# A change to a kernel

A Trainium2 kernel in raw Bass. Each change is traced through the code before it is run; then its result is given, and at the end why.

## The inputs

From the reference program:

~~~python
D_MODEL = 1024
BATCH = 1
SEQ = 512
DEPTH = 2
GRID_W = 64
CTX_LEN = 256
NORM_EPS = 1e-6
HEAD_DIM = D_MODEL // 16
GLA_HEADS = 4
GLA_DV = HEAD_DIM
GLA_DK = HEAD_DIM // 2
GLA_GATE_RANK = 16
GLA_TAU = 16.0
GLA_CHUNK = 64
NAT_HEADS = 4
NAT_DH = HEAD_DIM
NAT_WIN_R = 8
NAT_WIN_C = 16
DIFF_HEADS = 4
DIFF_DH = HEAD_DIM
Q_BLOCK = 128
ROPE_BASE = 10000.0
PEER_HEADS = 8
PEER_NKEYS = 128
PEER_EXPERTS = PEER_NKEYS * PEER_NKEYS
PEER_QDIM = 128
PEER_HALF = PEER_QDIM // 2
PEER_TOPK = 16
PEER_TOKEN_BLOCK = 128
GLA_WIDTH = GLA_HEADS * GLA_DV
NAT_WIDTH = NAT_HEADS * NAT_DH
DIFF_WIDTH = DIFF_HEADS * 2 * DIFF_DH
MIX_WIDTH = GLA_WIDTH + NAT_WIDTH + DIFF_WIDTH
PROJ_SIZES = (GLA_HEADS * GLA_DK, GLA_HEADS * GLA_DK, GLA_WIDTH, GLA_WIDTH, GLA_GATE_RANK, GLA_GATE_RANK,
              NAT_WIDTH, NAT_WIDTH, NAT_WIDTH, DIFF_WIDTH, DIFF_WIDTH, DIFF_WIDTH)
PROJ_WIDTH = sum(PROJ_SIZES)
kernel_name = "hybrid_gla_natten_diffattn_peer_dit"
def setup_inputs(seed: int = 0) -> dict:
    key = jax.random.key(seed)
    ks = jax.random.split(key, 21)
    D = D_MODEL
    def nrm(k, shape, s):
        return jax.random.normal(k, shape, jnp.float32) * s
    return {
        "x": nrm(ks[0], (BATCH, SEQ, D), 1.0),
        "c": nrm(ks[1], (BATCH, D), 1.0),
        "ctx": nrm(ks[2], (BATCH, CTX_LEN, D), 1.0),
        "c_ctx": nrm(ks[3], (D,), 1.0),
        "ada_w": nrm(ks[4], (DEPTH, D, 6 * D), 0.5 * D ** -0.5),
        "ada_b": nrm(ks[5], (DEPTH, 6 * D), 0.01),
        "norm1_g": 1.0 + nrm(ks[6], (DEPTH, D), 0.02),
        "norm2_g": 1.0 + nrm(ks[7], (DEPTH, D), 0.02),
        "w_in": nrm(ks[8], (DEPTH, D, PROJ_WIDTH), D ** -0.5),
        "gla_gate_up": nrm(ks[9], (DEPTH, 2, GLA_GATE_RANK, GLA_HEADS * GLA_DK), GLA_GATE_RANK ** -0.5),
        "gla_gate_b": 1.0 + nrm(ks[10], (DEPTH, 2, GLA_HEADS * GLA_DK), 0.1),
        "gla_norm_g": 1.0 + nrm(ks[11], (DEPTH, GLA_WIDTH), 0.02),
        "nat_rpb": nrm(ks[12], (DEPTH, NAT_HEADS, 2 * NAT_WIN_R - 1, 2 * NAT_WIN_C - 1), 0.1),
        "diff_lambda": nrm(ks[13], (DEPTH, 4, DIFF_DH), 0.1),
        "diff_norm_g": 1.0 + nrm(ks[14], (DEPTH, DIFF_WIDTH), 0.02),
        "w_out": nrm(ks[15], (DEPTH, MIX_WIDTH, D), MIX_WIDTH ** -0.5),
        "peer_wq": nrm(ks[16], (DEPTH, D, PEER_HEADS * PEER_QDIM), D ** -0.5),
        "peer_subkeys": nrm(ks[17], (DEPTH, 2, PEER_NKEYS, PEER_HALF), PEER_HALF ** -0.5),
        "peer_u": nrm(ks[18], (DEPTH, PEER_EXPERTS, D), D ** -0.5),
        "peer_v": nrm(ks[19], (DEPTH, PEER_EXPERTS, D), PEER_HEADS ** -0.5),
        "final_g": 1.0 + nrm(ks[20], (D,), 0.02),
    }
def setup_inputs(seed=0):
    import zlib
    import numpy as np
    out = dict(_drawn_inputs(seed))
    spreads = {}
    factors = {'ada_b': 3.184,
     'norm1_g': 5.821,
     'norm2_g': 15.387,
     'gla_gate_b': 5.074,
     'gla_norm_g': 8.0,
     'nat_rpb': 8.0,
     'diff_lambda': 5.866,
     'diff_norm_g': 37.867,
     'final_g': 8.747}
    for name, (base, spread) in spreads.items():
        noise = np.random.default_rng([zlib.crc32(name.encode()), seed]).standard_normal(out[name].shape)
        drawn = base * np.exp(spread * noise) if base else spread * noise
        out[name] = jnp.asarray(drawn.astype(out[name].dtype))
    for name, factor in factors.items():
        out[name] = (out[name] * factor).astype(out[name].dtype)
    return out
~~~

## The kernel

This version passes the check below. Parts that the changes do not touch are left out, as marked.

~~~python
from contextlib import ExitStack
from math import exp as _exp
import numpy as np
import concourse.bass as bass
from concourse import mybir
ALU = mybir.AluOpType
ACT = mybir.ActivationFunctionType
F32 = mybir.dt.float32
U8 = mybir.dt.uint8
U32 = mybir.dt.uint32
AX_X = mybir.AxisListType.X
P = 128
D = 1024
KD = D // P
DEPTH = 2
HIDDEN = 4
# ... lines 17 to 21 left out
EPS = 1e-6
# ... lines 23 to 32 left out
PH, TOPK, NKEYS = 8, 16, 128
SLOTS = PH * TOPK
# ... lines 35 to 39 left out
RING = 8
# ... lines 41 to 70 left out
        self.nc, self.name, self.sems, self.gathers, self.stack = nc, name, [], [], ExitStack()
# ... lines 72 to 109 left out
        self.eng, self.sem, self.count = eng, sem, 0
# ... lines 111 to 120 left out
def row_bcast(ap, n=P):
    return bass.AP(ap.tensor, ap.offset, [[0, n]] + [list(x) for x in ap.ap][-1:])
# ... lines 123 to 126 left out
        mm = nc.tensor.matmul(acc[32 * strip:32 * strip + 2], m.silu[:, :, k], w[:, 512 * strip:512 * strip + 512],
                              start=k == 0, stop=k == KD - 1)
# ... lines 129 to 142 left out
        spread = st.ps("spread", [P, 4, 512])
        cond = st.sb("cond", [2 * KD, P])
        silu_rows = st.sb("silurows", [2 * KD, P])
        rows = st.sb("rows", [P, 512])
        junk = HT[:].rearrange("p k n -> p (k n)")[:, 0:D]
        acc = st.ps("acc", [P, 512])
# ... lines 149 to 152 left out
        silu_ready, used, added, squared = st.sem("silu"), st.sem("used"), st.sem("added"), st.sem("squared")
# ... lines 154 to 231 left out
def mod_row(m, l, ctx, which):
    return m.mods[l].rearrange("s (w d) -> s w d", w=6)[ctx, which]
def norm_modulate(nc, m, l, gain, which, t0, t1, HT, st, block, ht, rows_of, H=None, after=None, ready=False):
    sc, sh, g, junk = rows_of[:, 0:2], rows_of[:, 2:4], rows_of[:, 4], rows_of[:, 5]
    stat = st.sb("stat", [P, 4, NT])
# ... lines 237 to 239 left out
    rows, ssq, mean, root, inv = (st.sem(x) for x in ("mod_rows", "ssq", "mean", "root", "inv"))
    coef, hs, hb, trs, shifts = (st.sem(x) for x in ("coef", "hscaled", "h", "htr", "shifts"))
    ev0, ev1 = ht
    tiles = list(range(t0, t1))
# ... lines 244 to 325 left out
        acc = st.ps("acc", [P, BANKS, 512])
# ... lines 327 to 331 left out
            mod = st.ps("mod", [P, 512])
# ... lines 333 to 457 left out
        m.X = sb("X", [P, NT, D])
# ... lines 459 to 468 left out
        m.ug = [ctx.enter_context(nc.semaphore(f"u_rows{i}")) for i in range(RING)]
        m.vg = [ctx.enter_context(nc.semaphore(f"v_rows{i}")) for i in range(RING)]
# ... lines 471 to 475 left out
def layer(nc, m, l, stop, out):
    t0 = CT if l == DEPTH - 1 else 0
    with nc.sbuf_tensor(f"Y{l}", [P, NT, D], F32) as Y:
        with nc.sbuf_tensor(f"PR{l}", [P, NT, PROJ], F32) as PR:
            with nc.sbuf_tensor(f"HT{l}", [P, KD, TOK], F32) as HT, nc.sbuf_tensor(f"W{l}", [P, PROJ_RING, KD, 512], F32) as w:
# ... lines 481 to 502 left out
def gla(nc, m, l, PR, Y):
# ... lines 504 to 506 left out
    with ExitStack() as ctx:
        def sb(name, shape):
            return ctx.enter_context(nc.sbuf_tensor(f"gla{l}_{name}", shape, F32))
        QT, KT = sb("QT", [P, TOK]), sb("KT", [P, TOK])
        B = sb("B", [P, 2, NT, P + 1])
        QW = sb("QW", [P, 2, TOK])
        S = sb("S", [P, 2, NT, 256])
# ... lines 514 to 522 left out
        U = st.sb("U", [P, 2, 256])
        tr = st.ps("tr", [P, 2, 512])
        Z = st.ps("Z", [P, 2, 1024])
        acc = st.ps("acc", [P, 2, 512])
# ... lines 527 to 643 left out
def gla_scores(nc, m, l, t0, PR, Y, QT, KT, B, QW, S, orders):
    tiles = [(d, t) for d in range(2) for t in range(t0, NT)]
    n_dir = NT - t0
    BANKS = 6
    OPERANDS_AT, EVACUATE_AT = 1, 3
    with Stage(nc, f"glascore{l}") as st:
# ... lines 650 to 653 left out
        A = st.sb("A", [P, 2, HEADS, P])
        levels = A[:].rearrange("p b h i -> p (b h) i")
        sc = st.ps("sc", [P, BANKS, 512])
        O = st.ps("O", [P, 2, 512])
# ... lines 658 to 804 left out
def attention(nc, m, l, PR, Y, kind):
# ... lines 806 to 813 left out
    units = [(t, h) for t in range(tq, NT) for h in range(HEADS)]
# ... lines 815 to 818 left out
    with Stage(nc, f"{kind}{l}") as st:
        QT, KT = st.sb("QT", [P, CQ, 2, TOK]), st.sb("KT", [P, CQ, TOK])
        E = st.sb("E", [P, 2, maps, TOK])
        AT = st.sb("AT", [P, 2, TOK])
        stat = st.sb("stat", [P, 3, 16])
        S = st.ps("S", [P, 2, 1024])
        tr = st.ps("tr", [P, 2, 512])
        O = st.ps("O", [P, 2, 512])
        names = ("prep", "evq", "evk", "scores", "negs", "exps", "sums", "chain", "probs", "trs", "eva", "evb", "outs",
                 "oev")
        prep, evq, evk, scores, negs, exps, sums, chain, probs, trs, eva, evb, outs, oev = (st.sem(x) for x in names)
# ... lines 830 to 1101 left out
        for half in range(2):
# ... lines 1103 to 1106 left out
def search(nc, dve, link, s, sems, ps, n):
# ... lines 1108 to 1111 left out
    for half in range(2):
# ... lines 1113 to 1116 left out
    for half in range(2):
# ... lines 1118 to 1122 left out
    for half in range(2):
# ... lines 1124 to 1127 left out
    for half in range(2):
        nc.vector.max_index(idx[:, half, 8:16], val[:, half, 8:16], s.rest[:, half])
    cand = s.cand[:, 0:PAIRS]
    for first, last, width, at in ((0, WIDE, TOPK, 0), (WIDE, TOPK, WIDE, WIDE * TOPK)):
        rows = last - first
# ... lines 1133 to 1187 left out
    for half in range(2):
# ... lines 1189 to 1219 left out
def retrieve(nc, dve, link, s, sems, ps, l, j, place):
    for h in range(PH):
        yield from search(nc, dve, link, s, sems, ps, PH * j + h)
    shift_scores(nc, s, sems)
    yield from split_places(nc, link, s, 0, PH)
    for first in (0, PH // 2):
        yield from choose(nc, link, s, sems, l, place, first)
    yield from soften(nc, dve, link, s, sems, j, place)
# ... lines 1228 to 1235 left out
def softmax_exp(nc, act, s, sems, j):
    act.wait_ge(sems.shifted, j + 1)
    nc.scalar.activation(s.soft[:], s.soft[:], ACT.Exp).then_inc(sems.soft, 1)
def search_sems(st):
    sems = Model()
    sems.queries, sems.keyed, sems.searched, sems.shifted, sems.soft, sems.chosen, sems.gated, sems.chain = (
        st.sem(x) for x in ("queries", "keyed", "searched", "shifted", "soft", "chosen", "gated", "chain"))
    return sems
def experts(nc, m, l, t0, Y, out):
    tiles = list(range(NT - HIDDEN, NT)) + list(range(CT, NT - HIDDEN)) + list(range(t0, CT))
    T = len(tiles)
    n_heads = T * HEADS
    rstat = m.rstat
    GROUPS, GROUP = 32, 4
    RGROUPS = RING // GROUP
    u_rows, v_rows = (m.a[n].rearrange("l e d -> (l e) d") for n in ("peer_u", "peer_v"))
# ... lines 1252 to 1270 stand in the diff
        s = Model()
        s.U, s.V = st.sb("U", [P, RING, D]), st.sb("V", [P, RING, D])
        w_out, wq = s.U, s.V
        s.H = Y
        s.QT = st.sb("QT", [P, NT, PH, P])
        rows = s.QT[:, 1:NT].rearrange("p t h n -> p t (h n)")
        n_s = len(norm_streams)
        g, sc, sh = rows[:, 0], rows[:, 1:1 + n_s], rows[:, 1 + n_s:1 + 2 * n_s]
        lent = st.sb("lent", [P, KD * TOK])
        HT = lent[:].rearrange("p (k n) -> p k n", n=TOK)
        s.spread, s.part_out = lent[:, 0:P * 32], lent[:, P * 32:P * 32 + D]
        s.G = st.sb("G", [P, 2, D])
# ... lines 1283 to 1285 left out
        s.rows = st.sb("adarows", [2, 2 * CW])
        half_out = st.sb("half", [P, 2, 512])
        gain, s.sub = st.sb("gain", [P, 512]), st.sb("sub", [P, NKEYS])
        stat = st.sb("stat", [P, 3, NT])
# ... lines 1290 to 1295 left out
        s.soft, s.sums = st.sb("soft", [P, SLOTS]), st.sb("sums", [P, 2, PH])
        s.chosen, s.expert, s.gate = st.sb("chosen", [P, 2, SLOTS]), st.sb("expert", [P, 2, SLOTS], U32), st.sb("gate", [P, 2, SLOTS])
        s.turned = st.sb("turned", [P, 2, P], U32)
        s.dots, s.gelu, s.w = st.sb("dots", [P, 2, SLOTS]), st.sb("gelu", [P, SLOTS]), st.sb("w", [P, SLOTS])
        s.iota = m.iota
        acc = st.ps("acc", [P, 2, 2, 512])
        ps = st.ps("keys", [P, 2, 512])
        tr = st.ps("tr", [P, 512])
        mod = st.ps("mod", [P, 512])
        out_acc, turn = acc[:, 0], acc[:, 1]
        sems = search_sems(st)
        ug, vg = m.ug, m.vg
# ... lines 1308 to 1313 left out
        squared, mean, root, hs, qprods, qev, subbed = (st.sem(x) for x in (
            "squared", "mean", "root", "h", "qprods", "qev", "subbed"))
        dots, gelus, weights, sums, scaled, zeroed, gates = (st.sem(x) for x in (
            "dots", "gelus", "weights", "vsums", "scaled", "zeroed", "gates"))
        xdone, next_rows, next_shift, next_coef, next_sq, next_mean, next_root, next_hs = (st.sem(x) for x in (
            "xdone", "nextrows", "nextshift", "nextcoef", "nextsq", "nextmean", "nextroot", "nexth"))
        next_turns, next_ht, next_prods, next_ev = (st.sem(x) for x in ("nextturns", "nextht", "nextprods", "nextev"))
        next_win, next_stored = [st.sem(f"nextw{b}") for b in range(2)], [st.sem(f"nextst{b}") for b in range(4)]
        etr, wtr, turned, spread = (st.sem(x) for x in ("etr", "wtr", "turned", "spread"))
        held_h = st.sem("heldh")
        adas, rows_in, modded, added, stored = (st.sem(x) for x in ("adas", "rowsin", "modded", "added", "stored"))
# ... lines 1325 to 1333 left out
        next_sc, next_sh = (s.QT[:, x].rearrange("p h n -> p (h n)") for x in (4, 5))
        next_g = lent[:, P * 32 + D:P * 32 + 2 * D]
        next_h = Y[:, 0]
        next_HT = Y[:, NT - HIDDEN:NT].rearrange("p t d -> p (t d)").rearrange("p (k n) -> p k n", k=KD)
        next_out = half_out[:].rearrange("p a (b n) -> p (a b) n", b=2)
        WIDTHS = [240] * 12 + [PROJ - 12 * 240]
        ROWS_AT = 4 * (T - 1)
        units = [(c, i) for c in range(2) for i in range(HIDDEN - 1)] + [(c, HIDDEN - 1) for c in range(2)]
# ... lines 1342 to 1356 stand in the diff
        QUERIES = 4 + PH
        def query_banks(i):
            return [tr[:], mod[:]] if i == 0 else [acc[:, 0, 0], acc[:, 0, 1]]
        def wide_columns(x):
            if len(wide) == 2:
                return x[:, wide[0][0] * P:wide[0][0] * P + 2 * P].rearrange("p (b n) -> p b n", b=1)
            return x.rearrange("p (b n) -> p b n", n=2 * P)[:, 0:3:2]
        def wide_bank(h, b):
# ... lines 1365 to 1433 stand in the diff
                sp.dma_start(gain[:], row_bcast(m.a["diff_norm_g"][l])).then_inc(gains, 16)
                sp.dma_start(sub_rows, m.a["peer_subkeys"][l].rearrange("s n d -> n s d")).then_inc(key_in, 16)
                for half, sem in ((0, w_in), (1, w_in2)):
                    cols = slice(512 * half, 512 * half + 512)
                    sp.dma_start(w_out[:, :, cols], m.a["w_out"][l].rearrange("(k p) n -> p k n", p=P)[:, :, cols]).then_inc(sem, 16)
                for x in range(2):
                    sp.dma_start(gate_row[:, x], row_bcast(mod_row(m, l, 1 - x, 2))).then_inc(gate_in, 16)
                sp.dma_start(g, row_bcast(m.a["norm2_g"][l])).then_inc(coef_in, 16)
                for x, stream in enumerate(norm_streams):
                    sp.dma_start(sc[:, x], row_bcast(mod_row(m, l, 1 - stream, 4))).then_inc(coef_in, 16)
                for x, stream in enumerate(norm_streams):
                    sp.dma_start(sh[:, x], row_bcast(mod_row(m, l, 1 - stream, 3))).then_inc(shift_in, 16)
# ... lines 1446 to 1449 left out
                for stream in streams:
                    sp.dma_start(s.G[:, stream], row_bcast(mod_row(m, l, stream, 5))).then_inc(gates, 16)
                if not more:
                    sp.wait_ge(qprods, QUERIES)
                    sp.dma_start(final_g, row_bcast(m.a["final_g"])).then_inc(final_in, 16)
                    for i, t in enumerate(tiles):
                        sp.wait_ge(next_hs, i + 1)
                        sp.dma_start(out[0, (t - CT) * P:(t - CT + 1) * P], Y[:, t]).then_inc(final_out, 16)
                    sp.wait_ge(final_out, 16 * T)
                if more:
                    sp.wait_ge(prods, 2 * T)
                    w, b = m.ada_w[l + 1].rearrange("(k p) n -> p k n", p=P), m.ada_b[l + 1:l + 2]
                    for i in range(CHUNKS):
                        if i:
                            sp.wait_ge(modded, i)
                        sp.dma_start(s.ada, w[:, :, i * CW:(i + 1) * CW]).then_inc(adas, 16)
                        if i % 2 == 0:
                            if i:
                                sp.wait_ge(stored, 16 * (i // 2))
                            if i == ROWS_AT:
                                sp.wait_ge(sems.searched, PH * T)
                                sp.dma_start(next_g, row_bcast(m.a["norm1_g"][l + 1])).then_inc(next_rows, 16)
                                sp.dma_start(next_sc, row_bcast(mod_row(m, l + 1, 0, 1))).then_inc(next_rows, 16)
                                sp.dma_start(next_sh, row_bcast(mod_row(m, l + 1, 0, 0))).then_inc(next_shift, 16)
                            for row in range(2):
                                sp.dma_start(s.rows[row:row + 1], b[:, i * CW:(i + 2) * CW]).then_inc(rows_in, 16)
                        else:
                            sp.wait_ge(added, i // 2 + 1)
                            sp.dma_start(m.mods[l + 1][:, (i - 1) * CW:(i + 1) * CW], s.rows[:]).then_inc(stored, 16)
                    sp.wait_ge(stored, 16 * (CHUNKS // 2))
                sp.wait_ge(gates, 16 * len(streams))
            @block.scalar
            def _(act):
                def evacuate(kind, i):
                    act.wait_ge(turns, place[kind, i] + 1)
                    nc.scalar.activation(turned_into(kind, i)[:, 0:4], turn[:, 0].rearrange("p (k n) -> p k n", n=P),
                                         ACT.Copy).then_inc(ev0, 1)
                def square(i):
                    act.wait_ge(added1, 2 * i + 2)
                    nc.scalar.activation(Y[:, tiles[i]], m.X[:, tiles[i]], ACT.Square, accum_out=stat[:, 0, i:i + 1]).then_inc(squared, 1)
                def square_root(i):
                    act.wait_ge(mean, i + 1)
                    nc.scalar.activation(stat[:, 2, i:i + 1], stat[:, 1, i:i + 1], ACT.Sqrt).then_inc(root, 1)
                def queries(i):
                    for b, bank in enumerate(query_banks(i)):
                        act.wait_ge(qprods, 2 * i + b + 1)
# ... lines 1496 to 1502 stand in the diff
                evacuate("y", 1)
                square(0)
# ... lines 1505 to 1530 left out
                def next_square(i):
                    act.wait_ge(xdone, i + 1)
                    if i:
                        act.wait_ge(next_sq, i)
                    nc.scalar.activation(half_out[:].rearrange("p a n -> p (a n)"), m.X[:, tiles[i]], ACT.Square,
                                         accum_out=stat[:, 0, i:i + 1]).then_inc(next_sq, 1)
# ... lines 1537 to 1544 left out
                def next_unit(u):
# ... lines 1546 to 1549 left out
                    else:
                        act.wait_ge(next_sq, HIDDEN)
                    nc.scalar.activation(next_out[:, u % 4, 0:WIDTHS[c]], ps[:, u % 2, 0:WIDTHS[c]], ACT.Copy).then_inc(next_ev, 1)
# ... lines 1553 to 1557 left out
                zero = m.iota[:, 0:1]
                nc.scalar.activation(s.spread, stretch(zero, P * 32), ACT.Copy).then_inc(zeroed, 1)
# ... lines 1560 to 1567 stand in the diff
                        act.wait_ge(wtr, j)
                        act.wait_ge(zeroed, 1)
                        act.wait_ge(sums, GROUPS * (j - 1))
                        for c in range(GROUP):
# ... lines 1572 to 1589 stand in the diff
                        load_chunk(1)
                        for i in range(HIDDEN - 1):
                            next_square(i)
# ... lines 1593 to 1595 left out
                        next_square(HIDDEN - 1)
                        for i in range(2, HIDDEN - 1):
                            next_square_root(i)
                            next_turned(i)
                        next_square_root(HIDDEN - 1)
                        for u in range(BEFORE):
# ... lines 1602 to 1610 left out
            def _(pe):
                def transposes(kind, i):
# ... lines 1613 to 1618 left out
                    for k in range(KD):
                        if kind == "y" and k == KD // 2:
                            pe.wait_ge(normed, i + 1)
                        mm = nc.tensor.transpose(turn[:, k // 4, (k % 4) * P:(k % 4 + 1) * P],
                                                 Y[:, tiles[i], k * P:(k + 1) * P], m.ident)
                    mm.then_inc(turns, 1)
                def project_out(i, half):
# ... lines 1626 to 1632 left out
                    for k in range(KD):
                        mm = nc.tensor.matmul(out_acc[:, half], turn_out[:, i % 2, k], w_out[:, k, half * 512:(half + 1) * 512],
                                              start=k == 0, stop=k == KD - 1)
                    mm.then_inc(prods, 1)
                def queries(i, banks=(0, 1)):
# ... lines 1638 to 1642 left out
                    for b, bank in enumerate(query_banks(i)):
# ... lines 1644 to 1647 left out
                        for c in range(4):
                            h = 4 * b + c
                            for k in range(KD):
                                mm = nc.tensor.matmul(bank[:, c * P:(c + 1) * P], wq[:, k, h * P:(h + 1) * P],
                                                      HT[:, k, tiles[i] * P:(tiles[i] + 1) * P], start=k == 0, stop=k == KD - 1)
                        mm.then_inc(qprods, 1)
                def wide_queries(h):
                    pe.wait_ge(qev, 3 + h)
                    for k in range(KD):
                        mm = nc.tensor.matmul(acc[:, 0, h % 2, 0:len(wide) * P].rearrange("p (b n) -> p b n", n=2 * P),
# ... lines 1658 to 1660 left out
                def scores(i, step):
                    if step % 2 == 0:
                        pe.wait_ge(qev, 2 * i + 1 + step // 2 if i < 2 else 4 + 4 * (step // 2 + 1))
                    key_scores(nc, pe, s, sems, ps, 4 * i + step, s.QT[:, i])
# ... lines 1665 to 1695 left out
                def next_turn(i):
# ... lines 1697 to 1703 left out
                    for k in range(KD):
                        mm = nc.tensor.transpose(ps[:, k // 4, (k % 4) * P:(k % 4 + 1) * P], next_h[:, k * P:(k + 1) * P], m.ident)
                    mm.then_inc(next_turns, 1)
                def next_product(u):
                    c, i = units[u]
                    if u == 0:
                        pe.wait_ge(next_ht, 2 * (HIDDEN - 1))
                    elif u == EARLY_UNITS:
                        pe.wait_ge(next_ht, 2 * HIDDEN)
                    if i == 0:
                        pe.wait_ge(next_win[c % 2], 16 * (c // 2 + 1))
                    if u >= 2:
                        pe.wait_ge(next_ev, u - 1)
                    for k in range(KD):
                        mm = nc.tensor.matmul(ps[:, u % 2, 0:WIDTHS[c]], next_HT[:, k, i * P:(i + 1) * P],
                                              next_w[:, c % 2, k, 0:WIDTHS[c]], start=k == 0, stop=k == KD - 1)
                    mm.then_inc(next_prods, 1)
                def modulation(i):
                    pe.wait_ge(adas, 16 * (i + 1))
                    if i >= 2 and i % 2 == 0:
                        pe.wait_ge(added, i // 2)
                    for k in range(KD):
                        mm = nc.tensor.matmul(mod[0:2, i % 2 * CW:i % 2 * CW + CW], m.silu[:, :, k], s.ada[:, k],
                                              start=k == 0, stop=k == KD - 1)
                    mm.then_inc(modded, 1)
                def turn_experts(j):
                    pe.wait_ge(sems.chosen, 2 * j + 2)
                    if j:
                        pe.wait_ge(spread, j)
                    nc.tensor.transpose(tr[:, 0:P], s.chosen[:, j % 2], m.ident).then_inc(etr, 1)
                def first_step():
                    for h in range(PH):
                        if more and h in (0, 4):
# ... lines 1737 to 1761 stand in the diff
                    if j > 1:
                        pe.wait_ge(spread, j - 1)
                    nc.tensor.transpose(tr[:, P:2 * P], s.w[:], m.ident).then_inc(wtr, 1)
# ... lines 1765 to 1804 stand in the diff
                def norm_heads(i):
                    t = tiles[i]
# ... lines 1807 to 1812 left out
                def evacuate(kind, i):
                    dve.wait_ge(turns, place[kind, i] + 1)
                    nc.vector.tensor_copy(turned_into(kind, i)[:, 4:8], turn[:, 1].rearrange("p (k n) -> p k n", n=P)).then_inc(ev1, 1)
# ... lines 1816 to 1835 left out
                finding = retrieve_by_halves(nc, dve, link, s, sems, ps, l)
# ... lines 1837 to 1876 left out
                rest_of_first = finding
                def add_out(j):
                    dve.wait_ge(sums, GROUPS * (j + 1))
                    if j == 0:
                        dve.wait_ge(gates, 16 * len(streams))
# ... lines 1882 to 1888 stand in the diff
                    nc.vector.tensor_tensor(m.X[:, tiles[j]], m.X[:, tiles[j]], s.part_out, ALU.add).then_inc(xdone, 1)
                def weigh(j):
                    dve.wait_ge(gelus, j + 1)
                    dve.wait_ge(sems.gated, j + 1)
# ... lines 1893 to 1919 stand in the diff
                        nc.vector.tensor_scalar(stat[:, 1, i:i + 1], stat[:, 0, i:i + 1], 1.0 / D, EPS, ALU.mult, ALU.add).then_inc(next_mean, 1)
                    else:
                        dve.wait_ge(next_root, i + 1)
                        link(nc.vector.reciprocal(stat[:, 1, i:i + 1], stat[:, 2, i:i + 1]))
                        dve.wait_ge(final_in, 16)
# ... lines 1925 to 1976 stand in the diff
    from concourse import mybir as _mybir
    from concourse.bass_utils import run_bass_kernel_spmd as _run
# ... lines 1979 to 1984 left out
    out = nc.dram_tensor("out_dram", (1, SEQ, D), F32, kind="ExternalOutput").ap()
# ... lines 1986 to 1988 left out
~~~

## The check

Each version is built for the chip and then run in the instruction-level simulator with its race detector on. The run must end, and the outputs must be finite and agree with the reference within bounds. A version can fail by a data race, a semaphore race, a deadlock, NaN or inf, wrong values, a read of memory that it has not written, or a refusal by the build. The simulator fills memory that was never written with NaN and refuses most reads of bytes that still belong to an earlier tile.

## Change 1, to the kernel above

~~~diff
--- before.py
+++ after.py
@@ -1252,19 +1252,12 @@
     more = l + 1 < DEPTH
     CW = 256
     CHUNKS = 6 * D // CW
-    MOD_AT, MOD_ADD = [4, 10, 16, 22], [56, 104]
-    STEP_AT, SIDE_AT = [0, 4, 8, 12], 8
-    EXPERTS_AT, WEIGHTS_AT, WTR_AT = 9, 2, 1
-    OUT_AT, HELD_AT = 28, 40
+    MOD_AT, FIRST_ADD = [8, 20], 104
+    STEP_AT = [0, 4, 8, 12]
+    OUT_AT = 4
     TURNED_AT = [76] + [48] * (T - 1)
-    HELD_STEPS = T - 1 if more else T
-    AHEAD_AT = {0: [92 + 4 * n for n in range(RING)], 1: [96 + 4 * n for n in range(RING)]}
-    LEAD, LAG = RING // 2, RING
-    ALONE = 5 * RING
-    LENT = ALONE // (2 * RING)
-    SIDE_STEP, HELD = 6, 6
-    U_ALL, V_ALL = T * SLOTS, T * SLOTS
-    TAIL = V_ALL - SLOTS - LAG
+    PLACES = 2 * RING
+    V_ALL = T * SLOTS
     streams = [0, 1] if t0 < CT else [0]
     norm_streams = [0, 1] if t0 < CT else [1]
     with Stage(nc, f"experts{l}") as st:
@@ -1342,15 +1335,15 @@
         units += [(c, i) for c in range(2, len(WIDTHS)) for i in range(HIDDEN)]
         EARLY_UNITS = 2 * (HIDDEN - 1)
         last_unit = {c: max(u for u, x in enumerate(units) if x[0] == c) for c in range(len(WIDTHS))}
-        UNITS_AT = [11, 11, 12, 12, 13, 13] + [g for g in range(15, 32) for _ in range(2)]
-        BEFORE = len(UNITS_AT)
-        TAIL_UNITS_AT = [2 + 2 * n for n in range(len(units) - BEFORE)]
-        TURN_AT = [8, 9, 11, 14]
-        MEAN_AT, SHIFT_AT, COEF_AT = [24, 30, 36, 46], [27, 33, 39, 49], 6
+        TURN_AT = [18, 20, 22, 27]
+        EARLY_AT = [23, 23, 24, 24, 25, 25] + [g for g in range(28, 32) for _ in range(2)]
+        BESIDE_U = 16
+        BEFORE = len(EARLY_AT) + BESIDE_U
+        TAIL_UNITS_AT = [2 + n for n in range(len(units) - BEFORE)]
         CLOSE_AT = [OUT_AT + 12, OUT_AT + 16]
         final_g, final_in, final_out = next_g, st.sem("finalin"), st.sem("finalout")
-        def h_bank(j):
-            return acc[:, 1 if j < 2 else j % 2].rearrange("p a b -> p (a b)")
+        def h_bank():
+            return acc[:, 1].rearrange("p a b -> p (a b)")
         def turned_into(kind, i):
             return turn_out[:, i % 2] if kind == "y" else HT[:, :, tiles[i] * P:(tiles[i] + 1) * P]
         wide = sorted((tiles[i], i) for i in range(2, T))
@@ -1365,69 +1358,54 @@
             return acc[:, 0, h % 2, b * 2 * P:(b + 1) * 2 * P]
         def token(k):
             return 32 * (k % GROUP) + k // GROUP
-        def u_count(n):
-            return 16 * (n // RING + 1 + (LENT if n >= SLOTS else 0))
-        def in_u_ring(v):
-            return v < ALONE and v // RING % 2 == 1 or v >= TAIL and (v - TAIL) // RING % 2 == 1
-        def v_slot(v):
-            b = v % RING
-            if v < ALONE:
-                turn, ring_of = v // (2 * RING) + 1, s.U if in_u_ring(v) else s.V
-                return (ring_of[:, b], ug[b], 16 * (SLOTS // RING + turn)) if in_u_ring(v) else (ring_of[:, b], vg[b], 16 * turn)
-            if v < TAIL:
-                return s.V[:, b], vg[b], 16 * (v // RING - LENT + 1)
-            q = (v - TAIL) // (2 * RING) + 1
-            if in_u_ring(v):
-                return s.U[:, b], ug[b], 16 * (U_ALL // RING + LENT + q)
-            return s.V[:, b], vg[b], 16 * (TAIL // RING - LENT + q)
+        def place_of(n):
+            if n < SLOTS:
+                return s.U[:, n % RING], ug[n % RING], 16 * (n // RING + 1)
+            turn, p = (n - SLOTS) // PLACES, (n - SLOTS) % PLACES
+            if p < RING:
+                return s.V[:, p], vg[p], 16 * (turn + 1)
+            return s.U[:, p - RING], ug[p - RING], 16 * (SLOTS // RING + turn + 1)
+        def u_number(j, k):
+            return 2 * SLOTS * j + k
+        def v_number(v):
+            return 2 * SLOTS * (v // SLOTS) + SLOTS + v % SLOTS
         with nc.Block() as block:
             @block.gpsimd
             def _(pool):
                 pool.wait_ge(prods, 2 * T)
-                def ask_u(j, k):
-                    n = j * SLOTS + k
-                    if k in (0, SLOTS // 2):
-                        pool.wait_ge(sems.chosen, 2 * j + 1 + 2 * k // SLOTS)
-                    if SLOTS <= n < SLOTS + RING:
-                        pool.wait_ge(sums, (ALONE - 2 * RING + k) // GROUP + 1)
-                    elif n >= RING:
-                        pool.wait_ge(dots, n - RING + 1)
-                    pool.indirect_dma_start(s.U[:, n % RING], None, u_rows, bass.IndirectOffsetOnAxis(
-                        ap=s.expert[:, j % 2, k:k + 1], axis=0)).then_inc(ug[n % RING], 16)
-                def ask_v(v):
-                    i, e = v // SLOTS, token(v % SLOTS)
-                    if v == 0:
-                        pool.wait_ge(qprods, QUERIES)
-                    if v % SLOTS == 0:
-                        pool.wait_ge(turned, i + 1)
-                    if v % GROUP == 0:
-                        if RING <= v < 2 * RING:
-                            pool.wait_ge(dots, SLOTS - RING + v % RING + GROUP)
-                        elif TAIL + RING <= v < TAIL + 2 * RING:
-                            pool.wait_ge(dots, U_ALL - RING + v % RING + GROUP)
-                        elif 2 * RING <= v < ALONE or v >= TAIL + 2 * RING:
-                            pool.wait_ge(sums, v // GROUP - 2 * RGROUPS + 1)
-                        elif v >= ALONE:
-                            pool.wait_ge(sums, v // GROUP - RGROUPS + 1)
-                    into, done, _ = v_slot(v)
-                    pool.indirect_dma_start(into, None, v_rows, bass.IndirectOffsetOnAxis(
-                        ap=s.turned[:, i % 2, e:e + 1], axis=0)).then_inc(done, 16)
+                def wait_free(n):
+                    if n < RING:
+                        return
+                    if n < SLOTS:
+                        was = n - RING
+                    elif n < SLOTS + RING:
+                        if n == SLOTS:
+                            pool.wait_ge(qprods, QUERIES)
+                        return
+                    else:
+                        was = n - PLACES
+                    j, k = was // (2 * SLOTS), was % (2 * SLOTS)
+                    if k < SLOTS:
+                        pool.wait_ge(dots, SLOTS * j + k + 1)
+                    elif k % GROUP == 0:
+                        pool.wait_ge(sums, GROUPS * j + (k - SLOTS) // GROUP + 1)
                 for j in range(T):
                     for k in range(SLOTS):
-                        ask_u(j, k)
-                        if j == 1 and LEAD <= k < SLOTS + LEAD - ALONE:
-                            ask_v(ALONE + k - LEAD)
-                        elif j < 2 and k in AHEAD_AT[j]:
-                            ask_v(j * SLOTS + AHEAD_AT[j].index(k))
-                        elif j >= 2 and (j - 1) * SLOTS + k - LAG >= SLOTS + RING:
-                            ask_v((j - 1) * SLOTS + k - LAG)
-                    if j == 0:
-                        for v in range(RING, ALONE):
-                            ask_v(v)
-                for v in range(TAIL, V_ALL):
-                    ask_v(v)
-                for v in range(V_ALL - 2 * RING, V_ALL):
-                    _, done, count = v_slot(v)
+                        if k in (0, SLOTS // 2):
+                            pool.wait_ge(sems.chosen, 2 * j + 1 + 2 * k // SLOTS)
+                        wait_free(u_number(j, k))
+                        into, done, _ = place_of(u_number(j, k))
+                        pool.indirect_dma_start(into, None, u_rows, bass.IndirectOffsetOnAxis(
+                            ap=s.expert[:, j % 2, k:k + 1], axis=0)).then_inc(done, 16)
+                    pool.wait_ge(turned, j + 1)
+                    for v in range(j * SLOTS, (j + 1) * SLOTS):
+                        e = token(v % SLOTS)
+                        wait_free(v_number(v))
+                        into, done, _ = place_of(v_number(v))
+                        pool.indirect_dma_start(into, None, v_rows, bass.IndirectOffsetOnAxis(
+                            ap=s.turned[:, j % 2, e:e + 1], axis=0)).then_inc(done, 16)
+                for v in range(V_ALL - PLACES, V_ALL):
+                    _, done, count = place_of(v_number(v))
                     pool.wait_ge(done, count)
             @block.sync
             def _(sp):
@@ -1496,7 +1474,7 @@
                         nc.scalar.activation(s.QT[:, i, 4 * b:4 * b + 4], bank.rearrange("p (h n) -> p h n", n=P),
                                              ACT.Copy).then_inc(qev, 1)
                 def hold_h(j):
-                    nc.scalar.activation(h_bank(j), s.H[:, tiles[j]], ACT.Copy).then_inc(held_h, 1)
+                    nc.scalar.activation(h_bank(), s.H[:, tiles[j]], ACT.Copy).then_inc(held_h, 1)
                 act.wait_ge(means, 1)
                 nc.scalar.activation(rstat[:, 2, 0:n_heads], rstat[:, 1, 0:n_heads], ACT.Sqrt).then_inc(roots, 1)
                 evacuate("y", 0)
@@ -1560,8 +1538,6 @@
                 for j in range(T + 1):
                     if j:
                         act.wait_ge(dots, SLOTS * j)
-                        if j == 1:
-                            hold_h(1)
                         if j > 1:
                             act.wait_ge(weights, j - 1)
                         nc.scalar.activation(s.gelu[:], s.dots[:, (j - 1) % 2], ACT.Gelu_apprx_tanh).then_inc(gelus, 1)
@@ -1572,18 +1548,13 @@
                             into = bass.AP(s.spread.tensor, s.spread.offset + c * 32 * 32, [[KD * TOK, P], [33, 32]])
                             ins = nc.scalar.activation(into, tr[:, P + 32 * c:P + 32 * c + 32], ACT.Copy)
                         ins.then_inc(spread, 1)
-                        if 2 <= j < HELD_STEPS:
-                            act.wait_ge(scaled, j - 1)
+                        if j < T:
                             hold_h(j)
-                    for i in [j - 2] if 2 <= j < T else [T - 2, T - 1] if j == T else []:
+                            softmax_exp(nc, act, s, sems, j)
                         if not more:
-                            next_square(i)
-                            act.wait_ge(next_mean, i + 1)
-                            nc.scalar.activation(stat[:, 2, i:i + 1], stat[:, 1, i:i + 1], ACT.Sqrt).then_inc(next_root, 1)
-                    if j == 1:
-                        softmax_exp(nc, act, s, sems, 1)
-                    if 0 < j < T - 1:
-                        softmax_exp(nc, act, s, sems, j + 1)
+                            next_square(j - 1)
+                            act.wait_ge(next_mean, j)
+                            nc.scalar.activation(stat[:, 2, j - 1:j], stat[:, 1, j - 1:j], ACT.Sqrt).then_inc(next_root, 1)
                     if more and j == T - 1:
                         act.wait_ge(sems.searched, PH * T)
                         load_chunk(0)
@@ -1737,25 +1708,28 @@
                             modulation(h // 4)
                         wide_queries(h)
                     turn_experts(0)
-                    scores(1, 0)
-                    for n in (2, 3):
-                        if more:
-                            modulation(n)
-                    scores(1, 1)
-                def beside(j, g):
+                def beside_u(j):
+                    turn_experts(j)
+                    if more:
+                        modulation(4 * j)
+                        modulation(4 * j + 1)
+                        if j == T - 1:
+                            for u in range(len(EARLY_AT), BEFORE):
+                                next_product(u)
+                def beside_v(j, g):
                     if j < T - 1 and g in STEP_AT:
                         scores(j + 1, STEP_AT.index(g))
                     if more and g in MOD_AT:
-                        modulation(4 * j + MOD_AT.index(g))
-                    if g == EXPERTS_AT:
-                        turn_experts(j)
-                    if more and j == T - 1:
+                        modulation(4 * j + 2 + MOD_AT.index(g))
+                    if more and j == T - 2:
                         for i in range(HIDDEN):
                             if TURN_AT[i] == g:
                                 next_turn(i)
-                        for u in range(BEFORE):
-                            if UNITS_AT[u] == g:
+                        for u in range(len(EARLY_AT)):
+                            if EARLY_AT[u] == g:
                                 next_product(u)
+                    if more and j == T - 1 and g in TAIL_UNITS_AT:
+                        next_product(BEFORE + TAIL_UNITS_AT.index(g))
                 def turn_weights(j):
                     pe.wait_ge(weights, j)
                     pe.wait_ge(turned, j)
@@ -1765,40 +1739,28 @@
                 def weighted_sum(i, g):
                     if g == 0:
                         pe.wait_ge(spread, i + 1)
-                        if i >= 2:
-                            pe.wait_ge(scaled, i - 1)
+                        if i:
+                            pe.wait_ge(scaled, i)
                     V = i * GROUPS + g
                     for c in range(GROUP):
-                        _, done, count = v_slot(V * GROUP + c)
+                        _, done, count = place_of(v_number(V * GROUP + c))
                         pe.wait_ge(done, count)
                     for half in range(2):
                         for c in range(GROUP):
                             e = 32 * c + g
-                            mm = nc.tensor.matmul(acc[32 * c:32 * c + 32, i % 2, half], s.spread[:, e * 32:e * 32 + 32],
-                                                  v_slot(V * GROUP + c)[0][:, 512 * half:512 * half + 512],
+                            mm = nc.tensor.matmul(acc[32 * c:32 * c + 32, 0, half], s.spread[:, e * 32:e * 32 + 32],
+                                                  place_of(v_number(V * GROUP + c))[0][:, 512 * half:512 * half + 512],
                                                   start=g == 0, stop=g == GROUPS - 1)
                     mm.then_inc(sums, 1)
-                first_step()
-                turn_weights(1)
-                ahead, behind = ALONE // GROUP, LAG // GROUP
-                for g in range(GROUPS + ahead):
-                    if g in (0, 3):
-                        scores(1, 2 + g // 3)
-                    if g >= ahead:
-                        beside(1, g - ahead)
-                    if g < GROUPS:
-                        weighted_sum(0, g)
-                for j in range(2, T + 1):
-                    for g in range(GROUPS if j < T else GROUPS + behind):
-                        if g == WTR_AT:
-                            turn_weights(j)
-                        if j < T:
-                            beside(j, g)
-                        elif more and g in TAIL_UNITS_AT:
-                            next_product(BEFORE + TAIL_UNITS_AT.index(g))
-                        V = (j - 1) * GROUPS + g - behind
-                        if V >= GROUPS:
-                            weighted_sum(V // GROUPS, V % GROUPS)
+                for j in range(T):
+                    if j == 0:
+                        first_step()
+                    else:
+                        beside_u(j)
+                    turn_weights(j + 1)
+                    for g in range(GROUPS):
+                        beside_v(j, g)
+                        weighted_sum(j, g)
             @block.vector
             def _(dve):
                 link = Chain(dve, sems.chain)
@@ -1882,7 +1844,7 @@
                     if j:
                         dve.wait_ge(xdone, j)
                     stream = 1 if tiles[j] < CT else 0
-                    nc.vector.tensor_tensor(s.part_out, acc[:, j % 2].rearrange("p a b -> p (a b)"), s.G[:, stream],
+                    nc.vector.tensor_tensor(s.part_out, acc[:, 0].rearrange("p a b -> p (a b)"), s.G[:, stream],
                                             ALU.mult).then_inc(scaled, 1)
                     yield
                     dve.wait_ge(scaled, j + 1)
@@ -1893,27 +1855,28 @@
                     if j:
                         dve.wait_ge(wtr, j)
                     nc.vector.tensor_tensor(s.w[:], s.gate[:, j % 2], s.gelu[:], ALU.mult).then_inc(weights, 1)
-                def next_norm(k):
-                    if k == COEF_AT:
-                        dve.wait_ge(next_rows, 32)
-                        nc.vector.scalar_tensor_tensor(out=next_sc, in0=next_sc, scalar=1.0, in1=next_g,
-                                                       op0=ALU.add, op1=ALU.mult).then_inc(next_coef, 1)
-                    elif k in MEAN_AT:
-                        i = MEAN_AT.index(k)
+                def next_coefficients():
+                    dve.wait_ge(next_rows, 32)
+                    nc.vector.scalar_tensor_tensor(out=next_sc, in0=next_sc, scalar=1.0, in1=next_g,
+                                                   op0=ALU.add, op1=ALU.mult).then_inc(next_coef, 1)
+                    for i in range(HIDDEN):
                         dve.wait_ge(next_sq, i + 1)
                         nc.vector.tensor_scalar(stat[:, 1, i:i + 1], stat[:, 0, i:i + 1], 1.0 / D, EPS, ALU.mult, ALU.add).then_inc(next_mean, 1)
-                    elif k in SHIFT_AT:
-                        i = SHIFT_AT.index(k)
-                        dve.wait_ge(next_root, i + 1)
-                        if i:
-                            dve.wait_ge(next_turns, i)
-                        else:
-                            dve.wait_ge(next_coef, 1)
-                            dve.wait_ge(next_shift, 16)
-                        link(nc.vector.reciprocal(stat[:, 1, i:i + 1], stat[:, 2, i:i + 1]))
-                        link(nc.vector.scalar_tensor_tensor(out=next_h, in0=m.X[:, tiles[i]], scalar=stat[:, 1, i:i + 1], in1=next_sc,
-                                                            op0=ALU.mult, op1=ALU.mult))
-                        nc.vector.tensor_tensor(next_h, next_h, next_sh, ALU.add).then_inc(next_hs, 1)
+                def next_norm(i):
+                    dve.wait_ge(next_root, i + 1)
+                    if i:
+                        dve.wait_ge(next_turns, i)
+                    else:
+                        dve.wait_ge(next_coef, 1)
+                        dve.wait_ge(next_shift, 16)
+                    link(nc.vector.reciprocal(stat[:, 1, i:i + 1], stat[:, 2, i:i + 1]))
+                    link(nc.vector.scalar_tensor_tensor(out=next_h, in0=m.X[:, tiles[i]], scalar=stat[:, 1, i:i + 1], in1=next_sc,
+                                                        op0=ALU.mult, op1=ALU.mult))
+                    nc.vector.tensor_tensor(next_h, next_h, next_sh, ALU.add).then_inc(next_hs, 1)
+                def add_rows(i):
+                    dve.wait_ge(modded, 2 * (i + 1))
+                    dve.wait_ge(rows_in, 32 * (i + 1))
+                    nc.vector.tensor_tensor(s.rows[:], s.rows[:], mod[0:2], ALU.add).then_inc(added, 1)
                 def close(i, part):
                     if part == 0:
                         dve.wait_ge(next_sq, i + 1)
@@ -1925,52 +1888,44 @@
                         nc.vector.scalar_tensor_tensor(out=Y[:, tiles[i]], in0=m.X[:, tiles[i]], scalar=stat[:, 1, i:i + 1], in1=final_g,
                                                        op0=ALU.mult, op1=ALU.mult).then_inc(next_hs, 1)
                 for j in range(T):
-                    finding = retrieve(nc, dve, link, s, sems, ps, l, j + 1, (j + 1) % 2) if j + 1 < T else iter(())
-                    adding = add_out(j - 2) if j >= 2 else iter(())
+                    adding = add_out(j - 1) if j else iter(())
                     for k in range(SLOTS):
-                        n = j * SLOTS + k
-                        dve.wait_ge(ug[n % RING], u_count(n))
-                        if j < HELD_STEPS and k == (0 if j < 2 else HELD_AT):
+                        rows, done, count = place_of(u_number(j, k))
+                        dve.wait_ge(done, count)
+                        if k == 0:
                             dve.wait_ge(held_h, j + 1)
-                        h = h_bank(j) if j < 2 or HELD_AT <= k and j < HELD_STEPS else s.H[:, tiles[j]]
-                        nc.vector.tensor_tensor_reduce(out=s.U[:, n % RING], in0=s.U[:, n % RING], in1=h,
+                        nc.vector.tensor_tensor_reduce(out=rows, in0=rows, in1=h_bank(),
                                                        scale=1.0, scalar=0.0, op0=ALU.mult, op1=ALU.add,
                                                        accum_out=s.dots[:, j % 2, k:k + 1]).then_inc(dots, 1)
-                        if j >= 2 and k == WEIGHTS_AT:
-                            weigh(j - 1)
                         if k in (OUT_AT, OUT_AT + 2):
                             next(adding, None)
                         elif k == TURNED_AT[j]:
                             dve.wait_ge(etr, j + 1)
                             nc.vector.tensor_copy(s.turned[:, j % 2], tr[:, 0:P]).then_inc(turned, 1)
-                        elif j == 0 and next(rest_of_first, "all chosen") is None:
-                            pass
-                        elif k >= SIDE_AT and (j or k % SIDE_STEP == 0):
-                            next(finding, None)
-                        if more and j == T - 1:
-                            next_norm(k)
-                        if not more and j >= 2 and k in CLOSE_AT:
-                            close(j - 2, CLOSE_AT.index(k))
-                        if more and k in MOD_ADD:
-                            i = 2 * j + MOD_ADD.index(k)
-                            dve.wait_ge(modded, 2 * (i + 1))
-                            dve.wait_ge(rows_in, 32 * (i + 1))
-                            nc.vector.tensor_tensor(s.rows[:], s.rows[:], mod[0:2], ALU.add).then_inc(added, 1)
+                        elif j == 0:
+                            next(rest_of_first, None)
+                        if not more and j and k in CLOSE_AT:
+                            close(j - 1, CLOSE_AT.index(k))
+                        if more and k == FIRST_ADD:
+                            add_rows(2 * j)
                     if j == 0:
                         for _ in soften(nc, dve, link, s, sems, 0, 0):
                             pass
-                        for _ in range(HELD):
-                            next(finding, None)
-                        weigh(0)
-                        for _ in finding:
+                    weigh(j)
+                    if j < T - 1:
+                        for _ in retrieve(nc, dve, link, s, sems, ps, l, j + 1, (j + 1) % 2):
                             pass
-                weigh(T - 1)
-                for j in (T - 2, T - 1):
-                    for _ in add_out(j):
-                        pass
-                    if not more:
-                        close(j, 0)
-                        close(j, 1)
+                    if more and j == T - 2:
+                        next_coefficients()
+                        for i in range(HIDDEN):
+                            next_norm(i)
+                    if more:
+                        add_rows(2 * j + 1)
+                for _ in add_out(T - 1):
+                    pass
+                if not more:
+                    close(T - 1, 0)
+                    close(T - 1, 1)
 def kernel(**inputs):
     import numpy as _np
     import concourse.bacc as _bacc
~~~

### Trace

1. Diff, hunk by hunk.
- Constants: MOD_AT becomes [8, 20], FIRST_ADD 104, OUT_AT 4; the AHEAD, LEAD and HELD machinery goes; PLACES = 16.
- Norm constants: TURN_AT [18, 20, 22, 27], EARLY_AT, BESIDE_U, and a single `h_bank()` on `acc[:, 1]`.
- Ring: `place_of`, `u_number` and `v_number` map gathers to s.U, s.V, ug and vg; the gpsimd queue is rewritten around `wait_free`.
- Scalar: hold_h for every tile into `acc[:, 1]`, softmax_exp(j) in trip j, next_square(j-1) when not `more`.
- Tensor: first_step shrinks; beside_u and beside_v replace beside; weighted_sum always uses `acc[:, 0]`.
- Vector: next_norm is split into next_coefficients and next_norm, add_rows is factored out, and the main loop runs retrieve and weigh between tiles.

2. Sizes. For layer 0, `more` is true and t0 = 0. There are 768 tokens, so NT = 6, CT = 2, T = 6 and tiles = [2, 3, 4, 5, 0, 1]. CHUNKS = 24, ROWS_AT = 4*(T-1) = 20. Layer 1 has T = 4.

3. Do the ring places and counts agree? u 0..127 go to U[n%8] with counts up to 16*16. v 0 is n = 128: turn 0, V[0], count 16, and pool waits `qprods` because wq lies in V. n = 136 is U[0], whose last user n = 120 is freed by `dots` 121; its count is 16*17 = 272. n = 144 reuses V[0] and waits `sums` 1. n = 256 (tile 1, u 0) has was = 240 and waits sums 29; n = 272 has was = 256 and waits dots 129; n = 384 has was = 368 and waits dots 241. Waits with `k % GROUP == 0` cover four rows of one group. For the last tile, n = 1535 gives turn 87 and p = 15, count 16*(16+88). Each reader takes its count from the same `place_of`, so this closes. Any reset of m.ug and m.vg between layers is in lines left out.

4. Can `acc[:, 1]` be overwritten while the dots read it? hold_h(j) follows `act.wait_ge(dots, SLOTS * j)`, and the vector queue waits `held_h` j+1 at k = 0. The tensor engine's new writes are in `acc[:, 0]`, other banks, as the PSUM bank-collision rule in the Trainium skill demands. The vector instruction takes one PSUM input and one SBUF input, which is legal. The write of hold_h(0) stands in lines left out.

5. Can `acc[:, 0]`, now single-buffered, be lost? weighted_sum(i, 0) waits `scaled` i, incremented by add_out(i-1), which runs in vector trip i at k = 4 after `sums` 32*i. Pool's v gathers of tile i-1 precede the u gathers of tile i and depend on no dots of tile i, so the wait at k = 4 can be met. Closed by `pe.wait_ge(scaled, i)`.

6. Does a middle trip turn round, say vector trip 1? Dots 128..255 run, with the wait for etr 2 at k = 48. beside_u(1) follows weighted_sum(0, 31), which needs spread 1 and scaled nothing, so turn_experts(1) runs once chosen is 4 and spread is 1. weigh(1) waits gelus 2, from scalar trip 2 after dots 256. turn_weights(2) follows from weights 2 and turned 2. scalar then waits wtr 2 and sums 32, increments spread 2, and does hold_h(2) and softmax_exp(2). retrieve(2) takes its scores from beside_v(1, 0/4/8/12) and its soft from that softmax. No cycle shows here.

7. Modulation in the first trips. first_step issues modulation 0 and 1; add_rows(0) at k = 104 waits modded 2 and makes added 1. beside_v(0, 8) and (0, 20) issue modulation 2 and 3; modulation(2) waits added 1. add_rows(1) at the end of vector trip 0 waits modded 4 and makes added 2. sync at i = 3 waits added 2, then stores. So when trip j ends, added is 2j+2. Trips 0 to 3 end with added 8, and the sequence is satisfied.

8. Trip j = T-2 = 4 needs its own look, since the next layer's norm moved there. Vector order at its end is: weigh(4), retrieve(5), next_coefficients(), four next_norm, and only then `add_rows(2 * j + 1)` = add_rows(9). Before next_coefficients, add_rows 0 to 8 have run, so added is 9. next_coefficients begins with `dve.wait_ge(next_rows, 32)`. Who increments next_rows, and when?

9. The two increments are in the sync loop at `if i == ROWS_AT`, i = 20. Sync gets there only through i = 19, which is odd: `sp.wait_ge(added, i // 2 + 1)` = added 10. At i = 20 it then waits modded 20 and stored 16*10 = 160, the tenth store being the one issued at i = 19. added 10 is add_rows(9). That instruction stands behind the vector queue's wait for next_rows 32. Vector waits for sync, and sync waits for vector.

10. Could another increment of `added` help? The only incrementing printed line for it in the new code is in add_rows, called once at FIRST_ADD and once at the trip's end. With general T, sync needs 2(T-1) while vector has issued 2T-3, so the miss of one does not rest on T. The removed code ran next_norm in trip T-1, when both adds of trip T-2 were behind it. The cycle is certain.

11. A second cycle lies beside it. In beside_v(4, 18) next_turn(0) comes before modulation(19) at g = 20. modded 20 is needed by sync at i = 20 before the next_rows loads. next_turn presumably waits next_hs, though its lines are left out. The first cycle stands without that.

12. Rest, briefly. softmax_exp now covers j = 1 to T-1 once each, matching one retrieve per tile. `turned[:, j % 2]` is rewritten at k = 48 after sums 32*j, so the gathers of tile j-2 are done. `rows` becomes a local name in the vector function; whether an unprinted line there reads the outer one first is not shown.

13. Weighing: no earlier race or wrong place was found in the gather ring, the PSUM banks or the double-buffered tables. In layer 0, at the end of trip 4, vector waits next_rows 32, sync waits added 10, and added 10 is queued behind the vector wait, on every schedule. The forecast is that the run stops there in a deadlock.

Verdict before the run: it deadlocks (chance of passing: 3 in 100).

### Result

The version deadlocked.

~~~text
DeadlockException: Deadlock detected!
simulate(): machine quiescent with 16 timeline(s) still parked — deadlock:
  core 0 I-10562: parked on SemWait { wait: SyncWait { sync_type: semaphore, id: 178, ant_name: Some("experts0_added"), wait_mode: sem_ge_imm, wait_value: Some(10), wait_reg: None }, receive_overhead_ns: 0 }
  core 0 I-10755: parked on SemWait { wait: SyncWait { sync_type: semaphore, id: 150, ant_name: Some("experts0_nextmean"), wait_mode: sem_ge_imm, wait_value: Some(1), wait_reg: None }, receive_overhead_ns: 8 }
  core 0 I-13644: parked on SemWait { wait: SyncWait { sync_type: semaphore, id: 148, ant_name: Some("experts0_nexth"), wait_mode: sem_ge_imm, wait_value: Some(1), wait_reg: None }, receive_overhead_ns: 12 }
  core 0 I-17909: parked on SemWait { wait: SyncWait { sync_type: semaphore, id: 154, ant_name: Some("experts0_nextrows"), wait_mode: sem_ge_imm, wait_value: Some(32), wait_reg: None }, receive_overhead_ns: 7 }
[cut]
~~~

## Trying a fix

Steps 8 to 11 found it: `nextrows` 32 and `added` 10 face each other; `nexth` 1 is step 11's (the message is cut). Loading at i = 18 opens both. `nextmean` 1 shows a scalar root pending; likely turns precede `next_square(3)`, so each mean must sit beside its norm.

~~~diff
--- before.py
+++ after.py
@@ -1331,5 +1331,5 @@
         next_out = half_out[:].rearrange("p a (b n) -> p (a b) n", b=2)
         WIDTHS = [240] * 12 + [PROJ - 12 * 240]
-        ROWS_AT = 4 * (T - 1)
+        ROWS_AT = 4 * (T - 1) - 2
         units = [(c, i) for c in range(2) for i in range(HIDDEN - 1)] + [(c, HIDDEN - 1) for c in range(2)]
         units += [(c, i) for c in range(2, len(WIDTHS)) for i in range(HIDDEN)]
@@ -1860,8 +1860,7 @@
                     nc.vector.scalar_tensor_tensor(out=next_sc, in0=next_sc, scalar=1.0, in1=next_g,
                                                    op0=ALU.add, op1=ALU.mult).then_inc(next_coef, 1)
-                    for i in range(HIDDEN):
-                        dve.wait_ge(next_sq, i + 1)
-                        nc.vector.tensor_scalar(stat[:, 1, i:i + 1], stat[:, 0, i:i + 1], 1.0 / D, EPS, ALU.mult, ALU.add).then_inc(next_mean, 1)
                 def next_norm(i):
+                    dve.wait_ge(next_sq, i + 1)
+                    nc.vector.tensor_scalar(stat[:, 1, i:i + 1], stat[:, 0, i:i + 1], 1.0 / D, EPS, ALU.mult, ALU.add).then_inc(next_mean, 1)
                     dve.wait_ge(next_root, i + 1)
                     if i:
~~~

At i = 18 sync needs `modded` 18, the ninth store and `searched` 48, all reachable before `next_coefficients`; `added` is then already 9. The loads still follow the last search, which guards `s.QT`. Modulation 19 follows once those loads are issued. The mean and norm order is that of the passing kernel. The remaining risk is a left-out wait or a later fault in the tail units, or in layer 1, that this stop hid. Chance of passing: 80 in 100.

The patched version passed the check.

The pass confirms that the two edits together let the run end without a deadlock; no chip ran it. The patch cures the fault and keeps the change's schedule. That the turns precede `next_square(3)` was a guess at left-out lines, and the second edit was not tested alone. "each mean must sit beside its norm" is too strong: the first three squares stand before those lines, so, if the guess holds, only the fourth mean had to move.

## Why change 1 failed

The rule comes from the code: a wait cannot be met by an increment queued behind it, nor by one on another queue that needs such an increment first. Before the change, `next_norm` ran in trip T-1, so both adds of trip T-2 stood ahead of its wait for the rows.

The same rule governs the means. The passing kernel's `MEAN_AT` and `SHIFT_AT` alternated mean and norm, so no norm stood behind a later tile's square.

The first cycle lies in the program's own waits, so a chip would hang too; the Trainium skill, "Debugging Trainium Hangs", lists an unsatisfiable set of semaphore waits as a cause.

The trace in hindsight. Steps 8 and 9 decided it, and step 10's general count also holds: 2T-2 needed, 2T-3 issued.

Step 11 guessed at the left-out lines of `next_turn`; the parked wait on `experts0_nexth` 1 supports it. In the patched version the loads need `modded` 18, met by modulation(17) in `beside_u(4)`, ahead of `next_turn(0)` at g = 18. The trace did not test `next_sq` 4 in `next_coefficients()`. Step 12's doubt about `rows` is eased, since the build reached the simulator. Step 3 left the reset of the ring semaphores to lines not printed.

To carry over. When work is moved to an earlier trip of one engine's loop, list what the other queue must already have passed before it makes the awaited increment, and check that nothing it needs now stands behind the moved wait.
